# Two dual-attention MLP layers, then two mixer layers with gated feed-forward

A Trainium2 kernel in raw Bass, and a series of changes to it. Each change is traced through the code, then its result is given.

The kernel runs two loops of `DEPTH` = 2 layers over 256 tokens: attention with two groups of eight heads and a squared-ReLU MLP, then mixer layers with gated feed-forward blocks. Weights stream by DMA into a ring of three `raw` slots; the scalar engine writes `w_hi`, the vector engine writes the remainder `w_lo`, and the tensor engine forms each weight product from three matmuls. The list `PLAN1` gives the order of the attention steps, and the tensor, scalar and vector engines walk it, each executing its own part. Projections, scores and turned probabilities use the PSUM tensor `work`, while transposed queries and keys and the head outputs use `acc`. Semaphores that count chunks (`hi_done`, `lo_done`, `used`, `proj_ready`) and heads (`exp_done`, `pT_ps`, `pTA`, `pTB`, `pv_done`) order the engines.

## The inputs

The reference program's inputs, by name, type and shape:

~~~text
x: float32 [1, 256, 1024]
norm1: float32 [2, 1024]
w_in: float32 [2, 1024, 2304]
q_norm: float32 [2, 64]
k_norm: float32 [2, 64]
out_norm_a: float32 [2, 512]
out_norm_b: float32 [2, 512]
w_out: float32 [2, 1024, 1024]
norm2: float32 [2, 1024]
w_mlp_in: float32 [2, 1024, 4096]
w_mlp_out: float32 [2, 4096, 1024]
final_norm: float32 [1024]
ln_g_2: float32 [2, 3, 1024]
ln_b_2: float32 [2, 3, 1024]
ffn_w_gate_2: float32 [2, 2, 1024, 2816]
ffn_w_up_2: float32 [2, 2, 1024, 2816]
ffn_w_down_2: float32 [2, 2, 2816, 1024]
w_in_2: float32 [2, 1024, 2304]
sgu_ln_g_2: float32 [2, 256]
sgu_ln_b_2: float32 [2, 256]
sgu_w_2: float32 [2, 4, 128, 128]
sgu_b_2: float32 [2, 4, 128]
sconv_w_2: float32 [2, 3, 256]
rg_conv_w_2: float32 [2, 4, 512]
rg_conv_b_2: float32 [2, 512]
rg_w_a_2: float32 [2, 8, 64, 64]
rg_b_a_2: float32 [2, 8, 64]
rg_w_i_2: float32 [2, 8, 64, 64]
rg_b_i_2: float32 [2, 8, 64]
rg_lambda_2: float32 [2, 512]
w_out_2: float32 [2, 1024, 1024]
~~~

## The kernel

This version passes the check below. Parts that the changes do not touch are left out, as marked.

~~~python
import math
from contextlib import ExitStack
import concourse.bass as bass
import numpy as np
from concourse import mybir
P = 128
SEQ, D, DEPTH, HD = 256, 1024, 2, 64
T = SEQ // P
KD = D // P
FF1, FF2 = 4096, 2816
NHA, NKV, NHB = 8, 2, 8
GROUP = NHA // NKV
IN_W = 2304
QKA = (NHA + NKV) * HD
VA0 = QKA
QB0 = VA0 + NKV * HD
VB0 = QB0 + 2 * NHB * HD
SCALE = HD ** -0.5
RMS_EPS, LN_EPS = 1e-6, 1e-5
ALPHA = (2.0 * DEPTH) ** 0.25
AH, CONV_B, CONV_C, CT = 4, 3, 4, 4
RG_C = 8.0
RING, CW = 3, 2048
BLK = CW // KD
NI1, NI2 = FF1 // BLK, FF2 // BLK
WIN = IN_W // BLK
# ... lines 27 to 30 left out
FFN = 3 * NI2
CH2 = 2 * FFN + WIN + len(OUT2)
assert CH1 % RING == 0 and CH2 % RING == 0 and FFN % RING == 0
ZORDER = [7, 8, 0, 1, 5, 6, 2, 3, 4]
C1 = 3 * KD
N2 = 6 * KD
LN0 = DEPTH * C1 + N2
M_CONV, M_CB, M_BA, M_BI, M_LAM = 0, 16, 20, 24, 28
M_SC, M_SGB = 32, 38
NM = 42
MX0 = LN0 + DEPTH * N2
NCOL = MX0 + DEPTH * NM
ORD1, ORD2, ORDP = 68, 150, 6
HEADS = [0, 4, 1, 5, 2, 6, 3, 7] + list(range(8, 16))
def plan1():
    plan = [("chunk", 0), ("split", 3), ("chunk", 1), ("split", 4), ("chunk", 2), ("split", 5), ("ropeA", 0)]
    plan += [("chunk", 3), ("split", 6), ("chunk", 4), ("split", 7), ("chunk", 5), ("split", 8), ("tA", 0)]
    plan += [("chunk", 6), ("score", 0), ("score", 1), ("ropeB", 0), ("chunk", 7), ("tB", 0), ("chunk", 8), ("split", 9)]
    for step in range(2, NHA + NHB + 3):
        plan += [(kind, e) for kind, e in (("score", step), ("turn", step - 2), ("pv", step - 3)) if 0 <= e < NHA + NHB]
        plan += {NHA + 2: [("ynorm", 0)], NHA + 3: [("yturn", 0)], NHA + 4: [("split", 10)]}.get(step, [])
    return plan + [("ynorm", 1), ("out", 0), ("split", 11), ("yturn", 1)]
PLAN1 = plan1()
ROWS = [
    [(name, l, n) for l in range(DEPTH) for name, n in (("norm1", 8), ("norm2", 8), ("out_norm_a", 4), ("out_norm_b", 4))],
    [(name, l, 24) for l in range(DEPTH) for name in ("ln_g_2", "ln_b_2")],
    [(name, l, n) for l in range(DEPTH) for name, n in (
        ("rg_conv_w_2", 16), ("rg_conv_b_2", 4), ("rg_b_a_2", 4), ("rg_b_i_2", 4), ("rg_lambda_2", 4), ("sconv_w_2", 6), ("sgu_b_2", 4))]
    + [("final_norm", 0, 8)],
]
NROWS = [DEPTH * C1, DEPTH * N2, DEPTH * NM + KD]
LAST_LN = LN0 - N2 + 2 * KD
def program(nc, ins, out):
    f32, f32r, i32 = mybir.dt.float32, mybir.dt.float32r, mybir.dt.int32
    bf16 = mybir.dt.bfloat16
    ALU, ACT, AX = mybir.AluOpType, mybir.ActivationFunctionType, mybir.AxisListType
    ds = bass.ds
    ctx = ExitStack()
    with ctx:
        def sb(name, shape, dt=f32):
            return ctx.enter_context(nc.sbuf_tensor(name, shape, dt))
        def sem(name):
            return ctx.enter_context(nc.semaphore(name))
# ... lines 74 to 123 left out
        def part(tensor, n, width):
            return tensor[:, :, :].rearrange("p a b -> p (a b)")[:, n * width:(n + 1) * width]
# ... lines 126 to 143 left out
        cxp = part(probT, 0, 2 * (SEQ + CONV_B - 1)).rearrange("p (c s) -> p c s", c=2)
        sgu_rows = part(qkTB, 0, AH * P).rearrange("p (h s) -> p h s", h=AH)
        sguT = part(logc, 0, AH * P).rearrange("p (h s) -> p h s", h=AH)
        affine = relu[:, :].rearrange("p (a s) -> p a s", a=2)
        h_hi_flat = h_hi[:, :, :].rearrange("p a b -> p (a b)")
        h_lo_flat = h_lo[:, :, :].rearrange("p a b -> p (a b)")
        def mixed(k, n=1):
            if k < 4:
                return [h[:, k * SEQ:(k + n) * SEQ] for h in (h_hi_flat, h_lo_flat)]
            return [a[:, k:k + n, :].rearrange("p a b -> p (a b)") for a in (a_hi, a_lo)]
        acc = ctx.enter_context(nc.psum_tensor("acc", [P, 4, 512], f32))
        work = ctx.enter_context(nc.psum_tensor("work", [P, 4, 512], f32))
        acc_flat = acc[:, :, :].rearrange("p a b -> p (a b)")
        work_flat = work[:, :, :].rearrange("p a b -> p (a b)")
        loaded = [sem(f"loaded{s}") for s in range(RING)]
        hi_done, lo_done, used = sem("hi_done"), sem("lo_done"), sem("used")
        x_loaded, id_loaded, tab_loaded, rows_loaded = (sem(n) for n in ("x_loaded", "id_loaded", "tab_loaded", "rows_loaded"))
        rowsT, cols_ready, zeroed, pads, conv_pads = (sem(n) for n in ("rowsT", "cols_ready", "zeroed", "pads", "conv_pads"))
        lam_abs, lam_exp, sp_ready = (sem(n) for n in ("lam_abs", "lam_exp", "sp_ready"))
        sums, x_done, sq_sum, xn_ready, xT, aT_hi, aT_lo, rstd_ready = (
            sem(n) for n in ("sums", "x_done", "sq_sum", "xn_ready", "xT", "aT_hi", "aT_lo", "rstd_ready"))
        gb_loaded, x_affine, x_scaled, pool_order = (sem(n) for n in ("gb_loaded", "x_affine", "x_scaled", "pool_order"))
        dve_order = sem("dve_order")
        gain_loaded, rope_tab, proj_ready, qk_sq, ropeA_done, ropeB_done = (
            sem(n) for n in ("gain_loaded", "rope_tab", "proj_ready", "qk_sq", "ropeA_done", "ropeB_done"))
# ... lines 169 to 181 left out
        BASE2 = DEPTH * CH1
        def g1(l, c):
            return l * CH1 + c
        def g2(l, c):
            return l * CH2 + (BASE2 + c)
        def round1(l, c):
            return l * (CH1 // RING) + (c // RING + 1)
        def round2(l, c):
            return l * (CH2 // RING) + (BASE2 // RING + c // RING + 1)
        block = ctx.enter_context(nc.Block())
        @block.sync
        def _(sp_):
            for t in range(T):
                sp_.dma_start(x_tok[:, t, :], ins["x"][t * P:(t + 1) * P, :]).then_inc(x_loaded, 16)
            def slot_free(g):
                sp_.wait_ge(lo_done, g + 1)
                sp_.sem_inc(passed_sp, 1)
            def load(g, slot, src, k):
                slot_free(g)
                sp_.dma_start(raw[:, slot, :].rearrange("p (k n) -> p k n", k=k), src).then_inc(loaded[slot], 16)
            def wide(name, l, at):
                return ins[name][ds(l, 1), :, ds(at, BLK)].rearrange("o (k p) n -> p (o k) n", p=P)
            def tall(name, l, at, k):
                return ins[name][ds(l, 1), ds(at, k * P), :].rearrange("o (k p) n -> p (o k) n", p=P)
# ... lines 206 to 249 left out
        def _(pool):
            n_order = [0]
            def link(ins_, base=0):
                n_order[0] += 1
                ins_.then_inc(pool_order, 1)
                pool.wait_ge(pool_order, base + n_order[0])
                pool.sem_inc(passed_pool, 1)
            nc.gpsimd.memset(bd[:, :, :, :], 0.0).then_inc(pads, 1)
            nc.gpsimd.memset(zero[:, :], 0.0).then_inc(zeroed, 1)
            pool.dma_start(rope_ax[:, :, :], ins["c_rope_ax"]).then_inc(tab_loaded, 16)
            pool.dma_start(rope_pt[:, :, :], ins["c_rope_pt"]).then_inc(tab_loaded, 16)
            pool.dma_start(logc[:, :, :], ins["c_logc"]).then_inc(tab_loaded, 16)
            pool.wait_ge(tab_loaded, 48)
            with pool.Fori(0, DEPTH) as l:
                pool.dma_start(qk_gain[:, 0:HD], ins["q_norm"][ds(l, 1), :].rearrange("o n -> (o n)").partition_broadcast(P))\
                    .then_inc(gain_loaded, 16)
                pool.dma_start(qk_gain[:, HD:], ins["k_norm"][ds(l, 1), :].rearrange("o n -> (o n)").partition_broadcast(P))\
                    .then_inc(gain_loaded, 16)
                pool.wait_ge(gain_loaded, l * 32 + 32)
                for t in range(T):
                    for h0, n, g0 in ((0, NHA, 0), (NHA, NKV, HD)):
# ... lines 271 to 273 left out
                            cg[:, t, span].rearrange("p (h d) -> p h d", d=HD),
                            rope_ax[:, t, 0:HD].unsqueeze(1).broadcast_to((P, n, HD)),
                            gain.unsqueeze(1).broadcast_to((P, n, HD)), ALU.mult).then_inc(rope_tab, 1)
                        for half in range(2):
                            for ax in range(2):
                                at = 32 * ax + 16 * half
                                other = 32 * ax + 16 * (1 - half)
                                nc.gpsimd.tensor_tensor(
                                    sg[:, t, span].rearrange("p (h d) -> p h d", d=HD)[:, :, at:at + 16],
                                    rope_ax[:, t, HD + at:HD + at + 16].unsqueeze(1).broadcast_to((P, n, 16)),
                                    gain[:, other:other + 16].unsqueeze(1).broadcast_to((P, n, 16)),
                                    ALU.mult).then_inc(rope_tab, 1)
                pool.wait_ge(pv_done, l * 16 + 16)
            def affine_and_scale(norm, bias, base, n_gb):
                pool.wait_ge(gb_loaded, n_gb)
                for t in range(T):
                    pool.wait_ge(xn_ready, (norm - 2 * DEPTH) * 4 + (2 * t + 2))
                    pool.wait_ge(xT, norm * 8 + 4 * (t + 1))
                    last = nc.gpsimd.tensor_tensor(xn[:, t, :], xn[:, t, :], g_bc[:, :], ALU.mult)
                    if bias:
                        link(last, base)
                        last = nc.gpsimd.tensor_tensor(xn[:, t, :], xn[:, t, :], b_bc[:, :], ALU.add)
                    last.then_inc(x_affine, 1)
                    pool.wait_ge(x_affine, (norm - 2 * DEPTH) * T + (t + 1))
                    pool.sem_inc(passed_pool, 1)
                    nc.gpsimd.tensor_scalar(x_tok[:, t, :], xn[:, t, :], ALPHA, None, ALU.mult).then_inc(x_scaled, 1)
            def load_gb(row):
                pool.dma_start(g_bc[:, :], ins["ln_g_2"][ds(row, 1), :].rearrange("o n -> (o n)").partition_broadcast(P))\
                    .then_inc(gb_loaded, 16)
                pool.dma_start(b_bc[:, :], ins["ln_b_2"][ds(row, 1), :].rearrange("o n -> (o n)").partition_broadcast(P))\
                    .then_inc(gb_loaded, 16)
            pool.dma_start(g_bc[:, :], ins["final_norm"].partition_broadcast(P)).then_inc(gb_loaded, 16)
            affine_and_scale(2 * DEPTH, False, 0, 16)
            base0 = n_order[0]
            with pool.Fori(0, DEPTH) as l:
# ... lines 309 to 311 left out
                for n, name in enumerate(("sgu_ln_g_2", "sgu_ln_b_2")):
                    pool.dma_start(sgu_gb[:, n, :], ins[name][ds(l, 1), :].rearrange("o n -> (o n)").partition_broadcast(P))\
                        .then_inc(mix_w, 16)
                pool.wait_ge(pads, 1)
                for n, name in enumerate(("rg_w_a_2", "rg_w_i_2")):
                    for odd in range(2):
                        pool.dma_start(bd[64 * odd:64 * odd + 64, n, :, 64 * odd:64 * odd + 64],
                                       ins[name][ds(l, 1), odd::2, :, :].rearrange("o h d e -> d (o h) e"))\
                            .then_inc(mix_bd, 16)
                pool.wait_ge(mix_w, l * 48 + 48)
                pool.sem_inc(passed_pool, 1)
                nc.gpsimd.affine_select(out=sgu_rows[:, :, :], in_=sgu_rows[:, :, :], pattern=[[0, AH], [-1, P]],
# ... lines 324 to 329 left out
        def _(act):
            def width(c, outs, at):
                return outs[c - at] * D if at <= c < at + len(outs) else CW
            def split_hi(g, rnd, slot, w=CW):
                act.wait_ge(loaded[slot], rnd * 16)
                act.wait_ge(used, g + 1)
                nc.scalar.activation(w_hi[:, slot, 0:w], raw[:, slot, 0:w], ACT.Copy).then_inc(hi_done, 1)
            def split1(l, c, it=0):
                if c < CH1 + 2:
                    split_hi(g1(l, c) + it * 6, round1(l, c) + it * 2, c % RING)
            def split2(l, c, it=0):
                if c < CH2 + 2:
                    split_hi(g2(l, c) + it * 3, round2(l, c) + it, c % RING, width(c, OUT2, FFN + WIN))
            def sum_squares(norm):
                for t in range(T):
                    act.wait_ge(x_done, norm * 4 + (2 * t + 2))
                    nc.scalar.activation(xn[:, t, :], x_tok[:, t, :], ACT.Square,
                                         accum_out=ss[:, t:t + 1]).then_inc(sq_sum, 1)
            def turned(norm, gain, bias=None):
                for k in range(KD):
                    if k % 2 == 0:
                        act.wait_ge(xT, norm * 8 + (4 + k // 2 + 1))
                    nc.scalar.activation(a_hi[:, k, :], work_flat[:, k * SEQ:(k + 1) * SEQ], ACT.Identity,
                                         bias=0.0 if bias is None else cols[:, ds(bias + k, 1)],
                                         scale=cols[:, ds(gain + k, 1)]).then_inc(aT_hi, 1)
            def evac_proj(l, c):
                act.wait_ge(used, g1(l, c) + 4)
                if c == 0:
                    act.wait_ge(rstd_ready, l + 1)
                for t in range(T):
                    last = nc.scalar.activation(proj[:, t, c * BLK:(c + 1) * BLK], work[:, c % 2, t * BLK:(t + 1) * BLK],
                                                ACT.Identity, bias=0.0, scale=rstd[:, t:t + 1])
                last.then_inc(proj_ready, 1)
            def attend(l, e):
                act.wait_ge(nmax_ready, l * 16 + (e + 1))
                if e >= 2:
                    act.wait_ge(pT_ps, l * 16 + (e - 1))
                for t in range(T):
                    src = work[:, 2 + e % 2, t * SEQ:(t + 1) * SEQ] if e < NHA else masked[:, e % 2, t * SEQ:(t + 1) * SEQ]
                    last = nc.scalar.activation(prob[:, e % 2, t * SEQ:(t + 1) * SEQ], src, ACT.Exp,
                                                bias=nmax[:, HEADS[e], t:t + 1], scale=SCALE if e < NHA else 1.0,
                                                accum_out=rsum[:, HEADS[e], t:t + 1])
                last.then_inc(exp_done, 1)
            def evac_pT(l, e):
                act.wait_ge(pT_ps, l * 16 + (e + 1))
                if e >= 2:
                    act.wait_ge(pv_done, l * 16 + (e - 1))
                nc.scalar.activation(probT[:, e % 2, :], work[:, e % 2, :], ACT.Copy).then_inc(pTB, 1)
            def y_squares(l, half):
                for t in range(T):
                    act.wait_ge(y_ready, l * 4 + (2 * half + t + 1))
                    nc.scalar.activation(sqs[:, t, 0:512], y_tok[:, t, half * 512:half * 512 + 512], ACT.Square,
                                         accum_out=ssy[:, 2 * half + t:2 * half + t + 1]).then_inc(y_sq, 1)
            def y_turned(l, half):
                act.wait_ge(yT_ps, l * 2 + (half + 1))
                src = acc_flat[:, 1024:2048]
                for k in range(4):
                    nc.scalar.activation(a_hi[:, 4 * half + k, :], src[:, k * SEQ:(k + 1) * SEQ], ACT.Identity, bias=0.0,
                                         scale=cols[:, ds(l * C1 + (2 * KD + 4 * half + k), 1)]).then_inc(yT_hi, 1)
            act.dma_start(ident[:, :], ins["c_ident"]).then_inc(id_loaded, 16)
            for n in range(3):
                act.dma_start(rows[n][0:NROWS[n], :], ins["rows"][sum(NROWS[:n]):sum(NROWS[:n + 1]), :]).then_inc(rows_loaded, 16)
            split1(0, 0)
            act.wait_ge(cols_ready, 4)
            split1(0, 1)
            with act.Fori(0, DEPTH) as l:
# ... lines 396 to 398 left out
                for kind, n in PLAN1:
# ... lines 400 to 403 left out
                    elif kind == "ropeA":
                        act.wait_ge(proj_ready, l * WIN + 3)
                        for t in range(T):
                            nc.scalar.activation(sqs[:, t, :], proj[:, t, 0:QKA], ACT.Square).then_inc(qk_sq, 1)
                    elif kind == "tA":
                        act.wait_ge(qkA_ps, l + 1)
                        nc.scalar.activation(qkTA[:, :, :].rearrange("p a b -> p (a b)"), acc_flat[:, 0:5 * SEQ], ACT.Copy)\
                            .then_inc(qkA_T, 1)
                    elif kind == "tB":
                        act.wait_ge(qkB_ps, l + 1)
                        nc.scalar.activation(qkTB[:, 0:4, :].rearrange("p a b -> p (a b)"), acc_flat[:, 0:1024], ACT.Copy)\
                            .then_inc(qB_T, 1)
                    elif kind == "score":
                        attend(l, n)
                    elif kind == "turn" and n >= NHA:
                        evac_pT(l, n)
                    elif kind == "yturn":
                        y_turned(l, n)
                        if n == 1:
                            split1(l, WIN + RING)
                        y_squares(l, n)
                split1(l, WIN + 1 + RING)
                split1(l, WIN + 2 + RING)
                sum_squares(l * 2 + 1)
                turned(l * 2 + 1, l * C1 + KD)
                split1(l, WIN + 3 + RING)
                def relu_u(l, i):
                    if not (isinstance(i, int) and i == 0):
                        act.wait_ge(h1_sq, l * NI1 + i)
                    nc.scalar.activation(relu[:, :], work[:, 0, :], ACT.Relu).then_inc(relu_done, 1)
                def hidden_hi(l, i, slot):
                    act.wait_ge(h1_sq, l * NI1 + i + 1)
                    nc.scalar.activation(h_hi[:, slot, :], hid[:, :], ACT.Copy).then_inc(h1_hi, 1)
                act.wait_ge(used, g1(l, MLP0) + 4)
                relu_u(l, 0)
                split1(l, MLP0 + 3)
                hidden_hi(l, 0, 0)
                def mlp_body(it, guard):
                    for j in range(3):
                        i, c = it * 3 + (1 + j), MLP0 + 1 + 2 * j
                        last = c + 6 * guard
                        act.wait_ge(used, g1(l, c) + it * 6 + 4)
                        relu_u(l, i)
                        split1(l, c + 3, it)
# ... lines 448 to 456 left out
            def ffn(l, f, cb):
                def silu(i):
                    if not (isinstance(i, int) and i == 0):
                        act.wait_ge(h2_f, (l * 2 + f) * NI2 + i)
                    nc.scalar.activation(relu[:, :], work[:, 0, :], ACT.Silu).then_inc(silu_done, 1)
                def hidden_hi(i, slot):
                    act.wait_ge(h2_f, (l * 2 + f) * NI2 + i + 1)
                    nc.scalar.activation(h_hi[:, slot, :], hid[:, :], ACT.Copy).then_inc(h2_hi, 1)
                act.wait_ge(used, g2(l, cb) + 4)
                silu(0)
# ... lines 467 to 483 left out
            with act.Fori(0, DEPTH) as l:
# ... lines 485 to 492 left out
                for j in range(WIN):
# ... lines 494 to 496 left out
                    if j < 2:
                        act.wait_ge(conv_pads, 2)
                        nc.scalar.activation(xrp[:, 2 * j:2 * j + 2, CONV_C - 1:], bank.rearrange("p (c s) -> p c s", c=2),
                                             ACT.Copy).then_inc(z_done, 1)
                    elif j < 4:
                        nc.scalar.activation((ug, vg)[j - 2], bank, ACT.Gelu_apprx_tanh).then_inc(z_done, 1)
                    elif j < 6:
                        nc.scalar.activation(gg[:, (j - 4) * 512:(j - 3) * 512], bank, ACT.Gelu_apprx_tanh).then_inc(z_done, 1)
                    elif j < 8:
                        nc.scalar.activation((bg, cgt)[j - 6], bank, ACT.Copy).then_inc(z_done, 1)
                    split2(l, c + RING)
                    if j == 5:
# ... lines 509 to 537 left out
        def _(dve):
            order = {"n": 0, "base": 0}
            def step(ins_):
                order["n"] += 1
                ins_.then_inc(dve_order, 1)
                return order["n"]
            def after(n):
                dve.wait_ge(dve_order, order["base"] + n)
            def link(ins_):
                after(step(ins_))
            def width(c, outs, at):
                return outs[c - at] * D if at <= c < at + len(outs) else CW
            def split_lo(g, slot, w=CW):
                dve.wait_ge(hi_done, g + 1)
                nc.vector.tensor_tensor(w_lo[:, slot, 0:w], raw[:, slot, 0:w], w_hi[:, slot, 0:w].bitcast(f32), ALU.subtract)\
                    .then_inc(lo_done, 1)
            def split1(l, c, it=0):
                split_lo(g1(l, c) + it * 6, c % RING)
            def split2(l, c, it=0):
                split_lo(g2(l, c) + it * 3, c % RING, width(c, OUT2, FFN + WIN))
            def rsqrt(dst, src, n, scale, eps):
                v, y, h, b = (nwt[:, r, 0:n] for r in range(4))
                link(nc.vector.tensor_scalar(v, src, scale, eps, ALU.mult, ALU.add))
                nc.vector.tensor_scalar(y.bitcast(i32), v.bitcast(i32), -0.5, float(0x5f3759df), ALU.mult, ALU.add)
                link(nc.vector.tensor_scalar(h, v, -0.5, None, ALU.mult))
                for turn in range(3):
                    link(nc.vector.tensor_tensor(b, y, y, ALU.mult))
                    link(nc.vector.tensor_tensor(b, b, h, ALU.mult))
                    last = nc.vector.scalar_tensor_tensor(dst if turn == 2 else y, b, 1.5, y, ALU.add, ALU.mult)
                    if turn < 2:
                        link(last)
                return last
            def turned(norm, gain):
                for k in range(KD):
                    dve.wait_ge(aT_hi, norm * KD + (k // 2 * 2 + 2))
                    nc.vector.scalar_tensor_tensor(a_lo[:, k, :], work_flat[:, k * SEQ:(k + 1) * SEQ], cols[:, ds(gain + k, 1)],
                                                   a_hi[:, k, :].bitcast(f32), ALU.mult, ALU.subtract).then_inc(aT_lo, 1)
            def turned_ln(norm, gain, bias):
                for k in range(KD):
                    dve.wait_ge(aT_hi, norm * KD + (k // 2 * 2 + 2))
                    link(nc.vector.tensor_scalar(affine[:, k % 2, :], work_flat[:, k * SEQ:(k + 1) * SEQ],
                                                 cols[:, ds(gain + k, 1)], cols[:, ds(bias + k, 1)], ALU.mult, ALU.add))
                    nc.vector.tensor_tensor(a_lo[:, k, :], affine[:, k % 2, :], a_hi[:, k, :].bitcast(f32), ALU.subtract)\
                        .then_inc(aT_lo, 1)
            def quarter_ready(norm, g, q):
                if q < 3:
                    dve.wait_ge(sums, (norm - 1) * 3 + (q + 1))
                else:
                    dve.wait_ge(used, g + 4)
            def residual(norm, g, factor):
                for q in range(4):
                    t, n = q // 2, q % 2
                    x = x_tok[:, t, n * 512:(n + 1) * 512]
                    quarter_ready(norm, g, q)
                    nc.vector.scalar_tensor_tensor(x, acc[:, q, :], factor[:, t:t + 1], x, ALU.mult, ALU.add).then_inc(x_done, 1)
            def layer_norm(norm, g, factor):
# ... lines 594 to 607 left out
                def normalise(t):
                    after(latest[t])
                    for n in range(2):
                        half = slice(n * 512, (n + 1) * 512)
                        nc.vector.tensor_scalar(xn[:, t, half], x_tok[:, t, half], mv[:, t, 0:1], rstd[:, t:t + 1],
                                                ALU.subtract, ALU.mult).then_inc(xn_ready, 1)
                for q in range(4):
                    t, n = q // 2, q % 2
# ... lines 616 to 652 left out
            def rope_global(l):
                for t in range(T):
                    dve.wait_ge(qk_sq, l * T + (t + 1))
                    link(nc.vector.tensor_reduce(ssA[:, t * 10:(t + 1) * 10], sqs[:, t, :].rearrange("p (h d) -> p h d", d=HD),
                                                 AX.X, ALU.add))
                link(rsqrt(rstdA[:, :], ssA[:, :], 20, 1.0 / HD, RMS_EPS))
                dve.wait_ge(rope_tab, l * 20 + 20)
                for t in range(T):
                    m = rope_b[:, t, :].rearrange("p (h d) -> p h d", d=HD)
                    link(nc.vector.tensor_tensor(m, proj[:, t, 0:QKA].rearrange("p (h d) -> p h d", d=HD),
                                                 rstdA[:, t * 10:(t + 1) * 10].unsqueeze(2).broadcast_to((P, NHA + NKV, HD)), ALU.mult))
                    nc.vector.tensor_tensor(rope_a[:, t, :], rope_b[:, t, :], cg[:, t, :], ALU.mult)
                    halves = [x[:, t, :].rearrange("p (a b c) -> p a b c", b=2, c=16) for x in (rope_b, sg, sqs)]
                    for b in range(2):
                        link(nc.vector.tensor_tensor(halves[2][:, :, b, :], halves[0][:, :, 1 - b, :], halves[1][:, :, b, :], ALU.mult))
                    for g in range(NKV):
                        q = slice(g * GROUP * HD, (g + 1) * GROUP * HD)
                        nc.vector.tensor_tensor(
                            qkA[:, t, 0:NHA * HD].rearrange("p (i g d) -> p g i d", g=NKV, d=HD)[:, g, :, :],
                            rope_a[:, t, q].rearrange("p (i d) -> p i d", d=HD),
                            sqs[:, t, q].rearrange("p (i d) -> p i d", d=HD), ALU.add)
                    nc.vector.tensor_tensor(qkA[:, t, NHA * HD:], rope_a[:, t, NHA * HD:], sqs[:, t, NHA * HD:], ALU.add)\
                        .then_inc(ropeA_done, 1)
            def rope_dilated(l):
                dve.wait_ge(tab_loaded, 48)
                dve.wait_ge(qkA_ps, l + 1)
                dve.wait_ge(proj_ready, l * WIN + 7)
                for t in range(T):
                    x = proj[:, t, QB0:VB0].rearrange("p (h d) -> p h d", d=HD)
# ... lines 682 to 694 left out
                    link(nc.vector.tensor_reduce(rinv[:, h, :], scores.rearrange("p (t s) -> p t s", t=T), AX.X, ALU.max))
                    nc.vector.tensor_scalar(nmax[:, h, :], rinv[:, h, :], -SCALE, None, ALU.mult).then_inc(nmax_ready, 1)
                else:
                    dve.wait_ge(exp_done, l * 16 + (e - 1))
                    link(nc.vector.scalar_tensor_tensor(masked[:, e % 2, :], scores, SCALE, logc_flat, ALU.mult, ALU.add))
                    nc.vector.tensor_reduce(nmax[:, h, :], masked[:, e % 2, :].rearrange("p (t s) -> p t s", t=T),
                                            AX.X, ALU.max, negate=True).then_inc(nmax_ready, 1)
            logc_flat = logc[:, :, :].rearrange("p t s -> p (t s)")
            def evac_pT(l, e):
                dve.wait_ge(pT_ps, l * 16 + (e + 1))
                if e >= 2:
                    dve.wait_ge(pv_done, l * 16 + (e - 1))
                nc.vector.tensor_copy(probT[:, e % 2, :], work[:, e % 2, :]).then_inc(pTA, 1)
            def y_norm(l, half):
                dve.wait_ge(pv_done, l * 16 + (8 * half + 8))
                hs_ = slice(8 * half, 8 * half + 8)
                link(nc.vector.reciprocal(rinv[:, hs_, :], rsum[:, hs_, :]))
                for t in range(T):
                    y = y_tok[:, t, half * 512:half * 512 + 512].rearrange("p (h d) -> p h d", d=HD)
                    o = acc[:, (2, 0)[half] + t, :].rearrange("p (h d) -> p h d", d=HD)
                    nc.vector.tensor_tensor(y, o, rinv[:, hs_, t].unsqueeze(2).broadcast_to((P, 8, HD)), ALU.mult).then_inc(y_ready, 1)
            def y_turned(l, half):
                src = acc_flat[:, 1024:2048]
                for k in range(4):
                    dve.wait_ge(yT_hi, l * 8 + (4 * half + k // 2 * 2 + 2))
                    nc.vector.scalar_tensor_tensor(a_lo[:, 4 * half + k, :], src[:, k * SEQ:(k + 1) * SEQ],
                                                   cols[:, ds(l * C1 + (2 * KD + 4 * half + k), 1)],
                                                   a_hi[:, 4 * half + k, :].bitcast(f32), ALU.mult, ALU.subtract).then_inc(yT_lo, 1)
            with dve.Fori(0, DEPTH) as l:
                order["n"], order["base"] = 0, l * ORD1 + setup
                turned(l * 2, l * C1)
                split1(l, 1)
                dve.wait_ge(sq_sum, l * 2 * T + T)
                rsqrt(rstd[:, :], ss[:, 0:T], T, 1.0 / D, RMS_EPS).then_inc(rstd_ready, 1)
                split1(l, 2)
                for kind, n in PLAN1:
                    if kind == "split":
                        split1(l, n)
                    elif kind == "ropeA":
                        rope_global(l)
                    elif kind == "ropeB":
                        rope_dilated(l)
                    elif kind == "tB":
                        dve.wait_ge(qkB_ps, l + 1)
                        nc.vector.tensor_copy(qkTB[:, 4:8, :].rearrange("p a b -> p (a b)"), acc_flat[:, 1024:2048]).then_inc(kB_T, 1)
                    elif kind == "score":
                        row_max(l, n)
                    elif kind == "turn" and n < NHA:
                        evac_pT(l, n)
                    elif kind == "ynorm":
                        y_norm(l, n)
                    elif kind == "yturn":
                        y_turned(l, n)
                split1(l, WIN + RING)
                dve.wait_ge(y_sq, l * 4 + 4)
                link(rsqrt(rstdy[:, :], ssy[:, :], 4, 1.0 / 512, RMS_EPS))
                split1(l, WIN + 1 + RING)
                dve.wait_ge(used, g1(l, WIN + 1) + 4)
                for t in range(T):
                    for n in range(2):
                        x = x_tok[:, t, n * 512:(n + 1) * 512]
                        link(nc.vector.scalar_tensor_tensor(x, work[:, 2 * t + n, :], rstdy[:, t:t + 1], x, ALU.mult, ALU.add))
                residual(l * 2 + 1, g1(l, MLP0 - 1), rstdy[:, T:])
                turned(l * 2 + 1, l * C1 + KD)
                split1(l, WIN + 2 + RING)
                dve.wait_ge(sq_sum, (l * 2 + 2) * T)
# ... lines 761 to 763 left out
                def square(l, i):
                    dve.wait_ge(relu_done, l * NI1 + i + 1)
                    if not (isinstance(i, int) and i == 0):
                        dve.wait_ge(h1_lo, l * NI1 + i)
                    nc.vector.tensor_tensor(hid[:, :], relu[:, :], relu[:, :], ALU.mult).then_inc(h1_sq, 1)
                def hidden_lo(l, i, slot):
                    dve.wait_ge(h1_hi, l * NI1 + i + 1)
                    nc.vector.tensor_tensor(h_lo[:, slot, :], hid[:, :], h_hi[:, slot, :].bitcast(f32), ALU.subtract).then_inc(h1_lo, 1)
                square(l, 0)
                split1(l, MLP0 + 3)
# ... lines 774 to 793 left out
            for t in range(T):
                for n in range(2):
                    half = slice(n * 512, (n + 1) * 512)
                    nc.vector.tensor_scalar(xn[:, t, half], x_tok[:, t, half], rstd[:, t:t + 1], None, ALU.mult).then_inc(xn_ready, 1)
            nc.vector.scalar_tensor_tensor(sv[0], lam, -1.0, lam, ALU.mult, ALU.max).then_inc(lam_abs, 1)
            dve.wait_ge(lam_exp, 1)
# ... lines 800 to 811 left out
            def ffn(l, f, cb):
                def hidden(i):
                    dve.wait_ge(silu_done, (l * 2 + f) * NI2 + i + 1)
                    if not (isinstance(i, int) and i == 0):
                        dve.wait_ge(h2_lo, (l * 2 + f) * NI2 + i)
                    nc.vector.tensor_tensor(hid[:, :], relu[:, :], work[:, 1, :], ALU.mult).then_inc(h2_f, 1)
                def hidden_lo(i, slot):
                    dve.wait_ge(h2_hi, (l * 2 + f) * NI2 + i + 1)
                    nc.vector.tensor_tensor(h_lo[:, slot, :], hid[:, :], h_hi[:, slot, :].bitcast(f32), ALU.subtract).then_inc(h2_lo, 1)
                split2(l, cb + 3)
                dve.wait_ge(used, g2(l, cb + 1) + 4)
# ... lines 823 to 838 left out
            with dve.Fori(0, DEPTH) as l:
# ... lines 840 to 925 left out
                nc.vector.tensor_tensor(mixed(2, 2)[1], yb,
                                        mixed(2, 2)[0].bitcast(f32), ALU.subtract).then_inc(y2_lo, 1)
                dve.wait_ge(y2_hi, l * 4 + 4)
                dve.wait_ge(y2_f, l * 2 + 2)
                nc.vector.tensor_tensor(mixed(4, 4)[1], r_gate,
                                        mixed(4, 4)[0].bitcast(f32), ALU.subtract).then_inc(y2_lo, 1)
                for j in range(len(OUT2) - 2):
                    split2(l, FFN + WIN + j + RING)
# ... lines 934 to 941 left out
        def _(pe):
            def chunk_ready(g):
                pe.wait_ge(lo_done, g + 4)
            def weights(slot, k, at, n):
                return [w[:, slot, k + at:k + at + n] for w in (w_hi, w_lo)]
            def product(dst, left, right, start, stop=False):
                (lh, ll), (rh, rl) = left, right
                nc.tensor.matmul(dst, lh, rh, start=start, stop=False, skip_group_check=True)
                nc.tensor.matmul(dst, lh, rl, start=False, stop=False, skip_group_check=True)
                return nc.tensor.matmul(dst, ll, rh, start=False, stop=stop, skip_group_check=True)
            def turn_norm(norm, src, ready, at0):
                for t in range(T):
                    for k in range(KD):
# ... lines 955 to 958 left out
                        if k % 2 == 1:
                            last.then_inc(xT, 1)
            def by_tokens(g, slot, bank, norm=None):
                chunk_ready(g)
                for k in range(KD):
# ... lines 964 to 969 left out
                last.then_inc(used, 1)
            def by_features(g, slot, bank, norm=None):
                chunk_ready(g)
                for k in range(KD):
# ... lines 974 to 978 left out
                last.then_inc(used, 1)
            def down(g, slot, left, nk, dst=acc, start=False, stop=False, quarters=False):
                chunk_ready(g)
                def part_of(k, t, n):
                    hi, lo = left(k)
                    tok = slice(t * P, (t + 1) * P)
                    return product(dst[:, 2 * t + n, :], (hi[:, tok], lo[:, tok]), weights(slot, k * D, n * 512, 512),
                                   start=start and k == 0, stop=stop and k == nk - 1)
                if quarters:
                    for t in range(T):
                        for n in range(2):
                            for k in range(nk):
                                last = part_of(k, t, n)
                            last.then_inc(used if t == T - 1 and n == 1 else sums, 1)
                else:
                    for k in range(nk):
# ... lines 995 to 998 left out
            def open_sums():
                for b in range(4):
                    nc.tensor.matmul(acc[:, b, 0:2], zero[:, :], zero[:, 0:2], start=True, stop=False, skip_group_check=True)
            pe.sem_inc(used, RING)
            def score(l, e):
                if e >= 2:
                    pe.wait_ge(exp_done, l * 16 + (e - 1))
# ... lines 1006 to 1010 left out
                else:
                    g, i, qT = h % 2, (h - NHA) // 2, qkTB
                    kT = 4 + i
                    if e == NHA:
                        pe.wait_ge(qB_T, l + 1)
                        pe.wait_ge(kB_T, l + 1)
                rows_ = slice(HD * g, HD * g + HD)
                for t in range(T):
                    last = nc.tensor.matmul(work[:, 2 + e % 2, t * SEQ:(t + 1) * SEQ], qT[rows_, i, t * P:(t + 1) * P],
                                            qT[rows_, kT, :], start=True, stop=True)
                last.then_inc(s_ready, 1)
            def turn(l, e):
                pe.wait_ge(exp_done, l * 16 + (e + 1))
                bank = work[:, e % 2, :]
                if e < 2:
                    pe.wait_ge(proj_ready, l * WIN + WIN)
                elif e < NHA + 2:
                    pe.wait_ge(pTA, l * 8 + (e - 1))
                else:
                    pe.wait_ge(pTB, l * 8 + (e - NHA - 1))
                for kt in range(T):
                    for t in range(T):
                        last = nc.tensor.transpose(bank[:, kt * SEQ + t * P:kt * SEQ + (t + 1) * P],
                                                   prob[:, e % 2, t * SEQ + kt * P:t * SEQ + (kt + 1) * P], ident[:, :])
                last.then_inc(pT_ps, 1)
            def apply(l, e):
                h = HEADS[e]
                if e < NHA:
                    pe.wait_ge(pTA, l * 8 + (e + 1))
                    v0, b0 = VA0 + (h // GROUP) * HD, 2
                else:
                    pe.wait_ge(pTB, l * 8 + (e - NHA + 1))
                    v0, b0 = VB0 + (h - NHA) * HD, 0
                if e == 0:
                    pe.wait_ge(qB_T, l + 1)
                    pe.wait_ge(kB_T, l + 1)
                at = (h % NHA) * HD
                for t in range(T):
                    for kt in range(T):
                        last = nc.tensor.matmul(acc[:, b0 + t, at:at + HD], probT[:, e % 2, kt * SEQ + t * P:kt * SEQ + (t + 1) * P],
                                                proj[:, kt, v0:v0 + HD], start=(kt == 0), stop=(kt == T - 1))
                last.then_inc(pv_done, 1)
            def out(l, j):
                k0, nk, group = sum(OUT1[:j]), OUT1[j], j // 2
                pe.wait_ge(yT_lo, l * 8 + 4 * (group + 1))
                down(g1(l, WIN + j), (WIN + j) % RING, lambda k: (a_hi[:, k0 + k, :], a_lo[:, k0 + k, :]), nk,
                     (work, acc)[group], start=(j % 2 == 0), stop=(j % 2 == 1), quarters=(j == len(OUT1) - 1))
            pe.wait_ge(id_loaded, 16)
# ... lines 1059 to 1066 left out
            with pe.Fori(0, DEPTH) as l:
                turn_norm(l * 2, x_tok, x_done, l * 8)
                for kind, n in PLAN1:
                    if kind == "chunk":
                        if n >= 2:
                            pe.wait_ge(proj_ready, l * WIN + (n - 1))
                        by_tokens(g1(l, n), n % RING, n % 2, l * 2 if n == 0 else None)
                    elif kind == "tA":
# ... lines 1075 to 1108 left out
                def hidden(slot):
                    return lambda k: (h_hi[:, slot, k * SEQ:(k + 1) * SEQ], h_lo[:, slot, k * SEQ:(k + 1) * SEQ])
# ... lines 1111 to 1122 left out
                def hidden(slot):
                    return lambda k: (h_hi[:, slot, k * SEQ:(k + 1) * SEQ], h_lo[:, slot, k * SEQ:(k + 1) * SEQ])
# ... lines 1125 to 1191 left out
    def rotation(p, half, theta):
        freqs = np.float32(theta) ** (-np.arange(half, dtype=np.float32) / np.float32(half))
        ang = p.astype(np.float32)[:, None] * freqs.astype(np.float32)[None, :]
        cos, sin = np.cos(ang.astype(np.float64)), np.sin(ang.astype(np.float64))
        return np.concatenate([cos, cos], -1), np.concatenate([-sin, sin], -1)
    def tiled(a):
        return np.ascontiguousarray(a.reshape(T, P, -1).transpose(1, 0, 2).astype(np.float32))
# ... lines 1199 to 1205 left out
_INS = {
# ... lines 1207 to 1211 left out
def kernel(**inputs):
# ... lines 1213 to 1222 left out
    for name, a in arrays.items():
        ins[name] = nc.dram_tensor(name, a.shape, mybir.dt.from_np(a.dtype), kind="ExternalInput").ap()
    out = nc.dram_tensor("y", (SEQ, D), mybir.dt.float32, kind="ExternalOutput").ap()
# ... lines 1226 to 1229 left out
~~~

## The check

Each version is built for the chip and then run in the instruction-level simulator with its race detector on. The run must end, and the outputs must be finite and agree with the reference within bounds. A version can fail by a data race (a PSUM bank conflict among them), a semaphore race, a deadlock, NaN or inf, wrong values, a read of memory that it has not written, or a refusal by the build. The simulator fills memory that was never written with NaN and refuses most reads of bytes that still belong to an earlier tile.

## Change 1, to the kernel above

~~~diff
--- before.py
+++ after.py
@@ -45,11 +45,14 @@
 def plan1():
     plan = [("chunk", 0), ("split", 3), ("chunk", 1), ("split", 4), ("chunk", 2), ("split", 5), ("ropeA", 0)]
     plan += [("chunk", 3), ("split", 6), ("chunk", 4), ("split", 7), ("chunk", 5), ("split", 8), ("tA", 0)]
-    plan += [("chunk", 6), ("score", 0), ("score", 1), ("ropeB", 0), ("chunk", 7), ("tB", 0), ("chunk", 8), ("split", 9)]
-    for step in range(2, NHA + NHB + 3):
-        plan += [(kind, e) for kind, e in (("score", step), ("turn", step - 2), ("pv", step - 3)) if 0 <= e < NHA + NHB]
-        plan += {NHA + 2: [("ynorm", 0)], NHA + 3: [("yturn", 0)], NHA + 4: [("split", 10)]}.get(step, [])
-    return plan + [("ynorm", 1), ("out", 0), ("split", 11), ("yturn", 1)]
+    plan += [("chunk", 6), ("score", 0), ("score", 1), ("ropeB", 0), ("chunk", 7), ("tB", 0), ("split", 9)]
+    plan += [("score", 2), ("score", 3), ("chunk", 8), ("turn", 0), ("turn", 1), ("pv", 0), ("pv", 1)]
+    between = {5: ("split", 10), 8: ("split", 11), NHA + 2: ("ynorm", 0), NHA + 5: ("yturn", 0)}
+    for step in range(4, NHA + NHB + 3):
+        plan += [(kind, e) for kind, e, least in (("score", step, 4), ("turn", step - 2, 2), ("pv", step - 3, 2))
+                 if least <= e < NHA + NHB]
+        plan += [between[step]] if step in between else []
+    return plan + [("ynorm", 1), ("out", 0), ("yturn", 1)]
 PLAN1 = plan1()
 ROWS = [
     [(name, l, n) for l in range(DEPTH) for name, n in (("norm1", 8), ("norm2", 8), ("out_norm_a", 4), ("out_norm_b", 4))],
@@ -153,6 +156,8 @@
             return [a[:, k:k + n, :].rearrange("p a b -> p (a b)") for a in (a_hi, a_lo)]
         acc = ctx.enter_context(nc.psum_tensor("acc", [P, 4, 512], f32))
         work = ctx.enter_context(nc.psum_tensor("work", [P, 4, 512], f32))
+        def turned_bank(e):
+            return (acc if e < 2 else work)[:, e % 2, :]
         acc_flat = acc[:, :, :].rearrange("p a b -> p (a b)")
         work_flat = work[:, :, :].rearrange("p a b -> p (a b)")
         loaded = [sem(f"loaded{s}") for s in range(RING)]
@@ -374,11 +379,11 @@
                 act.wait_ge(pT_ps, l * 16 + (e + 1))
                 if e >= 2:
                     act.wait_ge(pv_done, l * 16 + (e - 1))
-                nc.scalar.activation(probT[:, e % 2, :], work[:, e % 2, :], ACT.Copy).then_inc(pTB, 1)
+                nc.scalar.activation(probT[:, e % 2, :], turned_bank(e), ACT.Copy).then_inc(pTB, 1)
             def y_squares(l, half):
                 for t in range(T):
                     act.wait_ge(y_ready, l * 4 + (2 * half + t + 1))
-                    nc.scalar.activation(sqs[:, t, 0:512], y_tok[:, t, half * 512:half * 512 + 512], ACT.Square,
+                    nc.scalar.activation((sqs, rope_a)[half][:, t, 0:512], y_tok[:, t, half * 512:half * 512 + 512], ACT.Square,
                                          accum_out=ssy[:, 2 * half + t:2 * half + t + 1]).then_inc(y_sq, 1)
             def y_turned(l, half):
                 act.wait_ge(yT_ps, l * 2 + (half + 1))
@@ -421,7 +426,8 @@
                         y_turned(l, n)
                         if n == 1:
                             split1(l, WIN + RING)
-                        y_squares(l, n)
+                            y_squares(l, 0)
+                            y_squares(l, 1)
                 split1(l, WIN + 1 + RING)
                 split1(l, WIN + 2 + RING)
                 sum_squares(l * 2 + 1)
@@ -704,7 +710,7 @@
                 dve.wait_ge(pT_ps, l * 16 + (e + 1))
                 if e >= 2:
                     dve.wait_ge(pv_done, l * 16 + (e - 1))
-                nc.vector.tensor_copy(probT[:, e % 2, :], work[:, e % 2, :]).then_inc(pTA, 1)
+                nc.vector.tensor_copy(probT[:, e % 2, :], turned_bank(e)).then_inc(pTA, 1)
             def y_norm(l, half):
                 dve.wait_ge(pv_done, l * 16 + (8 * half + 8))
                 hs_ = slice(8 * half, 8 * half + 8)
@@ -1021,8 +1027,11 @@
                 last.then_inc(s_ready, 1)
             def turn(l, e):
                 pe.wait_ge(exp_done, l * 16 + (e + 1))
-                bank = work[:, e % 2, :]
+                bank = turned_bank(e)
                 if e < 2:
+                    pe.wait_ge(qB_T, l + 1)
+                    pe.wait_ge(kB_T, l + 1)
+                elif e < 4:
                     pe.wait_ge(proj_ready, l * WIN + WIN)
                 elif e < NHA + 2:
                     pe.wait_ge(pTA, l * 8 + (e - 1))
@@ -1041,9 +1050,6 @@
                 else:
                     pe.wait_ge(pTB, l * 8 + (e - NHA + 1))
                     v0, b0 = VB0 + (h - NHA) * HD, 0
-                if e == 0:
-                    pe.wait_ge(qB_T, l + 1)
-                    pe.wait_ge(kB_T, l + 1)
                 at = (h % NHA) * HD
                 for t in range(T):
                     for kt in range(T):
~~~

The change reorders `PLAN1` so `score` 2 and 3 precede `chunk` 8, turns heads 0 and 1 into `acc`, regroups `y_squares` and revises the waits of `turn` and `apply`. Two things are to be checked: whether every `acc` bank is drained before `turn` or `apply` rewrites it, and whether `attend` can get its `pT_ps` counts without the scalar engine first evacuating `chunk` 8.

`tB` fills `acc`. The scalar engine copies columns 0 to 1023 and raises `qB_T`; the vector engine copies 1024 to 2047 and raises `kB_T`. `turn` 0 waits for both at `l + 1` before it writes bank 0. `apply` 0 to 7 write banks 2 and 3 behind it, and the Trainium skill's page "TensorE: Matmul & The Clock Gate" has matmuls start in program order. `apply` 1 waits for `pTA` at `l * 8 + 2`, so both turned heads are copied out before `apply` 8 writes banks 0 and 1. Every bank is drained first.

In layer 0, `attend` 2 and 3 need `pT_ps` 1 and 2. Ahead of `turn` 0, `chunk` 8 needs `proj_ready` 7, which chunk 6 supplies. `turn` 0 and 1 need `exp_done` 1 and 2, from `attend` 0 and 1. None of these needs chunk 8 evacuated. `attend` 4 needs `turn` 2, whose `proj_ready` 9 comes from `evac_proj` 8, ahead of `attend` 4.

The adjacent `y_squares` calls write different buffers, `sqs` and `rope_a`, and the vector engine awaits `y_sq` before the next layer.

Verdict: it passes the check.

Result: the version passed the check.

## Change 2, to the kernel above

~~~diff
--- before.py
+++ after.py
@@ -1042,8 +1042,9 @@
                     pe.wait_ge(pTB, l * 8 + (e - NHA + 1))
                     v0, b0 = VB0 + (h - NHA) * HD, 0
                 if e == 0:
-                    pe.wait_ge(qB_T, l + 1)
-                    pe.wait_ge(kB_T, l + 1)
+                    pe.wait_ge(proj_ready, l * WIN + 3)
+                if e == NHA:
+                    pe.wait_ge(proj_ready, l * WIN + WIN)
                 at = (h % NHA) * HD
                 for t in range(T):
                     for kt in range(T):
~~~

The change replaces the `qB_T` and `kB_T` waits of `apply` at head 0 by a `proj_ready` wait, and adds a `proj_ready` wait at head `NHA`. Two things are to be checked: whether the copy of `acc` banks 2 and 3 into `qkTB` is complete before `apply` writes them, and whether the copy of banks 0 and 1 is complete before head `NHA` writes them.

The vector engine copies `acc` banks 2 and 3 with the `tensor_copy` that raises `kB_T`. Behind it in the same program come the `tensor_reduce` of `row_max` for head 2, wrapped in `link`, and `evac_pT` for head 0, which raises `pTA`. The Trainium skill's page "PSUM — Partial Sum Buffer" calls this queue strict FIFO, and `link` waits on `dve_order` for an instruction behind the copy. `apply` at head 0 still waits for `pTA` at `l * 8 + 1`, so the copy is over before banks 2 and 3 are written.

Heads 0 to 7 have `b0 = 2` and leave banks 0 and 1 alone. The scalar engine's copy of those raises `qB_T`. `score` at `e == NHA` still waits for `qB_T` and `kB_T` at `l + 1`; it stands at step 8, and `pv` 8 at step 11, on the same tensor queue. The copy precedes the write.

The new waits cannot block: `turn` for heads 0 and 1 already demands `proj_ready` at `l * WIN + WIN`, which is 9 in layer 0, before `apply` 0.

Verdict: it passes the check.

Result: the version passed the check.

## Change 3, on top of change 1

~~~diff
--- before.py
+++ after.py
@@ -45,14 +45,11 @@
 def plan1():
     plan = [("chunk", 0), ("split", 3), ("chunk", 1), ("split", 4), ("chunk", 2), ("split", 5), ("ropeA", 0)]
     plan += [("chunk", 3), ("split", 6), ("chunk", 4), ("split", 7), ("chunk", 5), ("split", 8), ("tA", 0)]
-    plan += [("chunk", 6), ("score", 0), ("score", 1), ("ropeB", 0), ("chunk", 7), ("tB", 0), ("split", 9)]
-    plan += [("score", 2), ("score", 3), ("chunk", 8), ("turn", 0), ("turn", 1), ("pv", 0), ("pv", 1)]
-    between = {5: ("split", 10), 8: ("split", 11), NHA + 2: ("ynorm", 0), NHA + 5: ("yturn", 0)}
-    for step in range(4, NHA + NHB + 3):
-        plan += [(kind, e) for kind, e, least in (("score", step, 4), ("turn", step - 2, 2), ("pv", step - 3, 2))
-                 if least <= e < NHA + NHB]
-        plan += [between[step]] if step in between else []
-    return plan + [("ynorm", 1), ("out", 0), ("yturn", 1)]
+    plan += [("chunk", 6), ("score", 0), ("score", 1), ("ropeB", 0), ("chunk", 7), ("tB", 0), ("chunk", 8), ("split", 9)]
+    for step in range(2, NHA + NHB + 3):
+        plan += [(kind, e) for kind, e in (("score", step), ("turn", step - 2), ("pv", step - 3)) if 0 <= e < NHA + NHB]
+        plan += {NHA + 2: [("ynorm", 0)], NHA + 3: [("yturn", 0)], NHA + 4: [("split", 10)]}.get(step, [])
+    return plan + [("ynorm", 1), ("out", 0), ("split", 11), ("yturn", 1)]
 PLAN1 = plan1()
 ROWS = [
     [(name, l, n) for l in range(DEPTH) for name, n in (("norm1", 8), ("norm2", 8), ("out_norm_a", 4), ("out_norm_b", 4))],
@@ -288,6 +285,11 @@
                                     rope_ax[:, t, HD + at:HD + at + 16].unsqueeze(1).broadcast_to((P, n, 16)),
                                     gain[:, other:other + 16].unsqueeze(1).broadcast_to((P, n, 16)),
                                     ALU.mult).then_inc(rope_tab, 1)
+                for c in range(WIN, WIN + RING):
+                    pool.wait_ge(hi_done, g1(l, c) + 1)
+                    pool.wait_ge(lo_done, g1(l, c) + 3)
+                    nc.gpsimd.tensor_tensor(w_lo[:, c % RING, :], raw[:, c % RING, :], w_hi[:, c % RING, :].bitcast(f32),
+                                            ALU.subtract).then_inc(lo_done, 1)
                 pool.wait_ge(pv_done, l * 16 + 16)
             def affine_and_scale(norm, bias, base, n_gb):
                 pool.wait_ge(gb_loaded, n_gb)
@@ -734,7 +736,7 @@
                 rsqrt(rstd[:, :], ss[:, 0:T], T, 1.0 / D, RMS_EPS).then_inc(rstd_ready, 1)
                 split1(l, 2)
                 for kind, n in PLAN1:
-                    if kind == "split":
+                    if kind == "split" and n < WIN:
                         split1(l, n)
                     elif kind == "ropeA":
                         rope_global(l)
@@ -751,6 +753,7 @@
                         y_norm(l, n)
                     elif kind == "yturn":
                         y_turned(l, n)
+                dve.wait_ge(lo_done, g1(l, WIN + RING) + 3)
                 split1(l, WIN + RING)
                 dve.wait_ge(y_sq, l * 4 + 4)
                 link(rsqrt(rstdy[:, :], ssy[:, :], 4, 1.0 / 512, RMS_EPS))
~~~

The change restores the earlier `PLAN1` and moves the `w_lo` subtraction for chunks `WIN` to `WIN + 2` from the vector engine to GpSimd. Two things are to be checked: whether the increments of `lo_done` by the two engines stay in chunk order, and whether the restored plan lets every wait in `turn`, `apply` and `attend` be met with heads 0 and 1 in `acc`.

In layer 0, chunk c's low split brings `lo_done` to c + 4, the count `chunk_ready` awaits. The vector engine's plan splits end at chunk 8, count 12. GpSimd waits for `g1(l, c) + 3`, which is 12 for chunk 9, and raises 13; the same wait puts 14 and 15 behind it. The vector engine waits for `g1(l, WIN + RING) + 3`, which is 15, before split 12 raises 16. Chunk order holds. GpSimd's `hi_done` wait also implies `used` at g + 1, so chunk c - 3 has left the slot.

The restored plan puts `chunk` 8 before `score` 2, so `evac_proj` 8 brings `proj_ready` to 9 before `attend` 2 waits. `turn` 0 and 1 wait for `qB_T` and `kB_T`, from the earlier `tB`; `turn` 2 and 3 find `proj_ready` 9. `apply` 0 follows `turn` 0 and writes banks 2 and 3. `apply` 1 waits for `pTA` 2, which empties banks 0 and 1 before `apply` 8.

Split 11 needs `used` 12, from chunk 8, and `out` 0 needs `lo_done` 13, from GpSimd, and `yT_lo` 4, from the earlier `yturn` 0, so no circle forms.

Verdict: it passes the check.

Result: the version passed the check.

## Change 4, on top of change 1

~~~diff
--- before.py
+++ after.py
@@ -1027,11 +1027,8 @@
                 last.then_inc(s_ready, 1)
             def turn(l, e):
                 pe.wait_ge(exp_done, l * 16 + (e + 1))
-                bank = turned_bank(e)
+                bank = work[:, e % 2, :]
                 if e < 2:
-                    pe.wait_ge(qB_T, l + 1)
-                    pe.wait_ge(kB_T, l + 1)
-                elif e < 4:
                     pe.wait_ge(proj_ready, l * WIN + WIN)
                 elif e < NHA + 2:
                     pe.wait_ge(pTA, l * 8 + (e - 1))
@@ -1050,6 +1047,9 @@
                 else:
                     pe.wait_ge(pTB, l * 8 + (e - NHA + 1))
                     v0, b0 = VB0 + (h - NHA) * HD, 0
+                if e == 0:
+                    pe.wait_ge(qB_T, l + 1)
+                    pe.wait_ge(kB_T, l + 1)
                 at = (h % NHA) * HD
                 for t in range(T):
                     for kt in range(T):
~~~

The change makes `turn` write every head to `work`, with a `proj_ready` wait for heads 0 and 1, and moves the `qB_T` and `kB_T` waits to `apply`. Two things are to be checked: whether `proj_ready` can reach `l * WIN + WIN` before `attend` needs `pT_ps` from head 0, and whether `evac_pT` reads the bank that `turn` wrote.

`evac_proj` raises `proj_ready` once per chunk, so in layer 0 chunks 0 to 7 give 8, and only the evacuation of chunk 8 gives 9. The scalar engine's plan reads `score` 2, `score` 3, `chunk` 8, so `attend` 2 stands ahead of that evacuation and waits for `pT_ps` at 1. The tensor engine's plan reads `score` 2, `score` 3, `chunk` 8, `turn` 0. Its `chunk` 8 needs `proj_ready` 7 and proceeds, then `turn` 0 waits for `l * WIN + WIN`, which is 9.

The circle is complete. The tensor engine holds at `turn` 0 with `proj_ready` at 8 until the scalar engine evacuates chunk 8. The scalar engine holds at `attend` 2 with `pT_ps` at 0 until `turn` 0 is done.

`turn` 0 would write `work[:, 0, :]`, while the vector engine's `evac_pT` still reads `turned_bank(0)`, which is `acc[:, 0, :]`. That is a second fault. `evac_pT` waits for `pT_ps` at 1, which `turn` 0 does not get to raise, so the deadlock is met first.

Verdict: it deadlocks.

Result: the version deadlocked.

~~~text
DeadlockException: Deadlock detected!
simulate(): machine quiescent with 19 timeline(s) still parked — deadlock:
  Core 0: PE waits for ACT, ACT waits for PE.
  The program has branches, so an instruction said to be still to come may never run.
  Core 0: PE is stuck at I-5566 (Matmult, kernel.py:1039): proj_ready (Sem133) is 8 and must be >= 9. ACT I
~~~
